# A change to a kernel

A Trainium2 kernel in raw Bass. Each change is traced through the code before it is run; then its result is given, and at the end why.

## The inputs

From the reference program:

~~~python
D_MODEL = 2048
BATCH = 1
SEQ = 256
DEPTH = 2
N_HEADS_MLA = 8
QK_NOPE_DIM = 128
QK_ROPE_DIM = 64
V_HEAD_DIM = 128
Q_LORA_RANK = 512
KV_LORA_RANK = 256
D_MLA = N_HEADS_MLA * V_HEAD_DIM
ROPE_THETA = 10000.0
Q_BLOCK = 128
POOL_WINDOWS = (2, 4, 8, 16)
N_POOL_GROUPS = 4
POOL_GROUP_DIM = 128
D_POOL = N_POOL_GROUPS * POOL_GROUP_DIM
N_CONV_HEADS = 4
CONV_HEAD_DIM = 128
D_CONV = N_CONV_HEADS * CONV_HEAD_DIM
CONV_WIDTH = 3
D_MIX = D_MLA + D_POOL + D_CONV
SPLIT_SIZES = (Q_LORA_RANK, KV_LORA_RANK, QK_ROPE_DIM, D_MLA, D_POOL, D_POOL, D_CONV, D_CONV, D_CONV, D_CONV)
D_IN_PROJ = sum(SPLIT_SIZES)
LN_EPS = 1e-5
RMS_EPS = 1e-6
DEEPNORM_ALPHA = (2 * DEPTH) ** 0.25
DEEPNORM_BETA = (8 * DEPTH) ** -0.25
DEPTH_2 = 1
HEAD_DIM = D_MODEL // 16
FOX_HEADS = 6
SWA_HEADS = 6
SWA_KV_HEADS = 2
MEM_HEADS = 4
MEM_LEN = 256
WINDOW = 128
D_FF = 5632
EPS = 1e-6
NEG_INF = -1e30
FOX_W = FOX_HEADS * HEAD_DIM
SWA_Q_W = SWA_HEADS * HEAD_DIM
MEM_W = MEM_HEADS * HEAD_DIM
def setup_inputs(seed=0):
    out = dict(first_inputs(seed))
    for name, value in second_inputs(seed + 1).items():
        if name != "x":
            out[name + "_2"] = value
    return out
def setup_inputs(seed=0):
    import zlib
    import numpy as np
    out = dict(_drawn_inputs(seed))
    spreads = {}
    factors = {'emb_ln_g': 4.604,
     'emb_ln_b': 4.037,
     'q_norm_g': 8.0,
     'kv_norm_g': 8.0,
     'pool_scale': 3.94,
     'b_out': 18.048,
     'ln_g': 3.582,
     'ln_b': 2.944,
     'ffn1_norm_2': 6.46,
     'mix_norm_2': 6.278,
     'mem_norm_2': 8.0,
     'fox_q_gain_2': 8.0,
     'fox_k_gain_2': 8.0,
     'swa_q_gain_2': 8.0,
     'swa_k_gain_2': 8.0,
     'swa_sinks_2': 31.352,
     'mem_q_gain_2': 8.0,
     'mem_k_gain_2': 8.0,
     'ffn2_norm_2': 7.394}
    for name, (base, spread) in spreads.items():
        noise = np.random.default_rng([zlib.crc32(name.encode()), seed]).standard_normal(out[name].shape)
        drawn = base * np.exp(spread * noise) if base else spread * noise
        out[name] = __import__('jax').numpy.asarray(drawn.astype(out[name].dtype))
    for name, factor in factors.items():
        out[name] = (out[name] * factor).astype(out[name].dtype)
    return out
~~~

## The kernel

This version passes the check below. Parts that the changes do not touch are left out, as marked.

~~~python
from contextlib import ExitStack
import numpy as np
import concourse.bass as bass
from concourse import mybir
F32 = mybir.dt.float32
F32R = mybir.dt.float32r
I32 = mybir.dt.int32
ALU = mybir.AluOpType
ACT = mybir.ActivationFunctionType
AX = mybir.AxisListType
P = 128
D = 2048
S = 256
KT = D // P
TB = S // P
DEPTH = 2
HEADS = 8
ROPE = 64
QLAT, KVLAT = 512, 256
KQ, KKV = QLAT // P, KVLAT // P
LATS = KQ + KKV + 1
# ... lines 22 to 28 left out
CHUNKS = 2
CT = FT // CHUNKS
HALF = CT // 2
QUAD = 32
WIDE = 6
WIDE_TILES = 4
# ... lines 35 to 61 left out
class Region:
    def __init__(self, name, slabs, pieces, tiles, groups):
        self.name, self.n, self.pieces, self.tiles, self.groups = name, slabs, pieces, tiles, groups
        self.blocks = sum(pieces)
def plan():
# ... lines 67 to 73 stand in the diff
            Region(f"in_d{layer}", 13, (8, 8), 13, 2),
            Region(f"out{layer}", KT, (8, 8), 4 * TB, 2), Region(f"mem{layer}", 4, (8, 8), 2 * TB, 2)]
    for part in (1, 2):
        if part == 2:
            regions += [Region("nat0", 8, (8, 8), 2 * TB, 2), Region("heads", 20, (8, 8), 5 * TB, 2),
# ... lines 79 to 87 left out
    for r in regions:
        r.s0, r.t0, r.g0 = s, t, g
        r.spare = int(r.name[:3] == "mem")
# ... lines 91 to 109 stand in the diff
        r.looped = r.up
        if r.looped:
            assert r.t0 % 2 == 0
            r.loop = (4, 8, 4)
        r.span = 4 if r.up else WIDE
# ... lines 115 to 126 left out
REGIONS = plan()
REG = {r.name: r for r in REGIONS}
HEADS_T0 = REG["nat0"].t0 + TB
ORDER = [r.name for r in REGIONS]
# ... lines 131 to 144 left out
SPLIT = 2
def region_of(s):
    return next(r for r in REGIONS if r.s0 <= s < r.s0 + r.n)
def released(s, piece):
    r = region_of(s)
    at = r.g0 + (s - r.s0) * r.groups
# ... lines 151 to 167 left out
def head_steps(put, n, slot, last):
    put(slot, "scores", n)
    put(slot + 1, "exps", n)
    put(slot + 2, "turn", n)
# ... lines 172 to 177 stand in the diff
MIX_ORDER = [(2, 0, 1, 3)] * DEPTH + [(0, 1, 2, 3)]
# ... lines 179 to 185 stand in the diff
                steps.setdefault((r.name, slot - first), []).append(step)
    if layer == 0:
        put(9, "tables")
# ... lines 189 to 196 left out
    for n, cut in enumerate(zip(LAT_MOVES, LAT_MOVES[1:])):
        put(8 + n, "lat_move", layer, *cut)
    put(13, "lat_split", layer)
# ... lines 200 to 207 stand in the diff
        put(24 + 2 * g if g < 3 else 31, "pool", layer, g)
        put(25 + 2 * g, "silu", layer, 8 + g, 9 + g)
        put(33 + 4 * g, "silu", layer, 12 + g, 13 + g)
        put(34 + 4 * g, "conv", layer, g)
    for slot, c in zip((44, 45), MIX_ORDER[layer]):
# ... lines 213 to 226 left out
    def put(slot, *step):
        where = (("nat0", slot) if slot < 8 else ("heads", slot - 8) if slot < 28 else ("nat1", slot - 28)
                 if slot < 32 else ("mixout", slot - 32))
        steps.setdefault(where, []).append(step)
# ... lines 231 to 239 left out
    for n, slot in enumerate((10, 11, 12, 13, 14, 15, 18, 19, 20, 21, 22, 23, 26, 27, 30, 30)):
        head_steps(put, MLA_ALL + n, slot, slot + 3 if n < FOX0 + 2 else 32)
    for slot, c in ((25, 0), (29, 1), (31, 2), (32, 3)):
# ... lines 243 to 248 left out
def ffn_steps():
# ... lines 250 to 258 left out
    def put(r, slot, *step):
        if slot >= r.n:
            r, slot = REGIONS[REGIONS.index(r) + 1], slot - r.n
        steps.setdefault((r.name, slot), []).append(step)
    for r in REGIONS:
        for e in range(r.n // WIDE if r.wide else 0):
            w, end = r.wide0 + e, WIDE * (e + 1)
            last = end == r.n
            moves = (0, 6, 11, 16) if last and r.name[-1] == "0" else (0, 3, 6, 9, 12, 16) if last and r.name[4] == "2" else (0, 4, 8, 12, 16)
# ... lines 268 to 270 left out
            if r.name == "wide11":
                for n in range(WIDE_TILES):
                    put(r, end + (4 if last else 5) + n // 2, "gain", "mix", WIDE_TILES * e + n)
                put(r, end + 5, "wide_square", e)
                put(r, end + (5 if last else 6), "wide_fold", e)
# ... lines 276 to 282 stand in the diff
    rank = {"mixv": 0, "turn": 1, "silu": 2, "exps": 2, "shift": 2, "factor": 2, "forget": 2, "square": 3, "headnorm": 3, "scores": 5}
    return {k: sorted(v, key=lambda x: rank.get(x[0], 4)) for k, v in steps.items()}
STEPS = {}
for _l in range(DEPTH):
    STEPS.update(layer_steps(_l))
# ... lines 288 to 291 left out
def build(nc, t):
    with ExitStack() as ctx:
        cursor = [(nc.sbuf_base + 31) // 32 * 32]
        def at(name, shape, dt, offset=None):
            size = int(np.prod(shape[1:])) * 4
            if offset is None:
                offset = cursor[0]
                cursor[0] += (size + 31) // 32 * 32
            return nc.alloc_sbuf_tensor_at(name, shape, dt, offset=offset)
        raw = at("raw", [P, RAW, 16 * P], F32)
        high = at("high", [P, SPLIT, 16 * P], F32R)
        low = at("low", [P, SPLIT, 16 * P], F32R)
        xs = at("xs", [P, KT, 2 * S], F32R)
# ... lines 305 to 312 left out
        KB = 1024
# ... lines 314 to 324 left out
        lat = at("lat", [P, 8, S], F32, work)
# ... lines 326 to 334 left out
        mix = at("mix", [P, KT, S], F32, work + 46 * KB)
# ... lines 336 to 347 left out
        up = at("up", [P, S], F32)
        prod = at("prod", [P, S], F32)
        unit_at = cursor[0]
        unit_silu = at("unit_silu", [P, TB, S], F32, unit_at)
# ... lines 352 to 359 stand in the diff
        stage = at("stage", [P, TB, 2 * S], F32)
        scale_b = at("scale_b", [P, 2 * S], F32)
        mem_stat = at("mem_stat", [P, 50], F32)
# ... lines 363 to 365 left out
        unit = at("unit", [P, 1], F32)
# ... lines 367 to 389 left out
        def sem(name):
            return ctx.enter_context(nc.semaphore(name))
# ... lines 392 to 396 left out
        products = sem("products")
        low_ready = sem("low_ready")
        stored = sem("stored")
# ... lines 400 to 423 left out
        unit_scaled = sem("unit_scaled")
        wide_out, wide_turned, wide_added, wide_squared, wide_folded = (
            sem(n) for n in ("wide_out", "wide_turned", "wide_added", "wide_squared", "wide_folded"))
# ... lines 427 to 432 stand in the diff
        pool_ready = sem("pool_ready")
        negmax = sem("negmax")
        scores_done, shifted, exps, probs, turns, turned_s, mixed, head_out = (
# ... lines 436 to 455 left out
        def walk(eng, slot, between, chain=None):
            for name in ORDER:
                r = REG[name]
                between(name)
                if r.looped:
                    first, span, runs = r.loop
# ... lines 462 to 496 left out
        def following(r, k, i):
            if i is not None or k + 1 < r.n:
                return r, k + 1, i
            at_ = ORDER.index(r.name) + 1
# ... lines 501 to 549 left out
        def wait_added(eng, r, kt):
# ... lines 551 to 553 left out
            else:
                eng.wait_ge(stored, r.t0 + kt - tail + 1)
        def mix_split(name):
            return {"out0": 0, "out1": 1}.get(name)
        def natural_at(r, k):
            if r.name == "nat0":
                return ((0, 0), (0, 1), (0, 2), (1, 0), (1, 1), (1, 2), (0, 3), (1, 3))[k]
# ... lines 561 to 567 stand in the diff
            if r.kind == "down":
                return [(k // 2, 2, r.g0 + 2 * k + 2, 8)] if k % 2 else []
            at_ = r.g0 + r.groups * k
            if r.kind == "uq":
                return [(3 * k + m, 0, at_ + 1 + m, 0) for m in range(3)]
# ... lines 573 to 576 left out
            group, q_ = natural_at(r, k)
# ... lines 578 to 591 left out
            if r.name[:3] == "mem" and tile >= TB:
# ... lines 593 to 597 left out
        def natural_dest(r, tile):
            if r.name == "heads" or r.name == "nat0" and tile >= TB:
                return heads_in(tile % TB)[:, :]
            if r.name[:3] == "mem":
                return (memv, stage)[tile // TB][:, tile % TB, :]
            dest = {"nat0": v_nat, "nat1": v_nat}.get(r.name, v_mla)
            c = tile // TB if r.name != "nat1" else 1
# ... lines 605 to 611 stand in the diff
                return kn[:, tile, :]
            if r.name[:4] == "in_b":
                return branch[:, 3, :] if tile % 2 == 0 else mix[:, 8 + tile // 2, :]
            if r.name[:4] in ("in_c", "in_d"):
                g, e = divmod(tile + (1 if r.name[:4] == "in_c" else 3), 4)
                return mix[:, 12 + g, :] if e == 0 else branch[:, e - 1, :]
            raise AssertionError(r.name)
        def head_spec(n):
            if n < MLA_ALL:
                h = n % HEADS
                rope = (rope_first, rope_late)[h // 4][:, h % 4, :]
                qk = [(q[:, h, :], kn[:, h, :]), (rope, key_high[:, :]), (rope, key_low[:, h // 4, :])]
                return "mla", h, qk, [v_mla[:, b, h * P:(h + 1) * P] for b in range(TB)], h
            m = n - MLA_ALL
            if m < SWA0:
                return "mem", m, [(feat[:, m, :], memk[:, m, :])], [
                    memv[:, b, m * P:(m + 1) * P] for b in range(TB)], m
            if m < FOX0:
                h = m - SWA0
                kv = h // (SWA // SWA_KV)
                return "swa", h, [(feat[:, MEM + SWA_KV + h, :], feat[:, MEM + kv, :])], [
                    v_nat[:, b, kv * P:(kv + 1) * P] for b in range(TB)], 4 + (h - 2) % SWA
            h = m - FOX0
            k_at = MEM + SWA_KV + SWA + 4 * (h // 2) + h % 2
            return "fox", h, [(feat[:, k_at + 2, :], feat[:, k_at, :])], [
                v_nat[:, b, (SWA_KV + h) * P:(SWA_KV + h + 1) * P] for b in range(TB)], 10 + h
# ... lines 638 to 645 left out
        def flat(a):
            return a.rearrange("p b s -> p (b s)")
        def pool_bank(r, g):
# ... lines 649 to 655 stand in the diff
        def lat_bank(unit, b):
            return flat(score[b][:, :, :]) if unit else acc[b][:, :]
        def lat_gain(layer, n):
# ... lines 659 to 661 left out
        def acc_of(r, T):
            if four_banks(r):
                return (acc[0][:, :], acc[1][:, :], flat(score[0][:, :, :]), flat(score[1][:, :, :]))[T % 4]
            if r.name == "mixout" and T < r.t0 + 2 or last_in(r, T) or r.name == "nat0" and T >= r.t0 + 2:
                return flat(score[T % 2][:, :, :])
            return acc[T % 2][:, :]
# ... lines 668 to 680 stand in the diff
            cut = AT["upto"][0]
            for n in range(2 * TB):
                b, w = n // 2, slice(n % 2 * D // 2, (n % 2 + 1) * D // 2)
                eng.dma_start(x_tok[:, b, w], t["x"][:, b, w]).then_inc(x_in[n], 16)
            eng.dma_start(par[:, 0:cut], t["par"][:, 0:cut]).then_inc(par_in, 16)
            def slot(r, k, i):
# ... lines 687 to 690 left out
                if i is None and s < 2:
                    for m in range(2) if s == 0 else []:
                        for n in range(2):
                            w = slice(8 * P * n, 8 * P * (n + 1))
                            eng.dma_start(raw[:, m, w], t[r.array][m, :, w]).then_inc(first_in[2 * m + n], 16)
                else:
                    w = slice(0, sum(widths_of(r, k)))
                    eng.dma_start(raw[:, s % RAW, w], t[r.array][val(r.a0 + k, 4, i), :, w]).then_inc(loaded[s % RAW], 16)
                if r.name[:4] == "in_b" and k == 1:
                    eng.wait_ge(stored, REG[f"uk{r.layer}"].t0)
# ... lines 701 to 707 stand in the diff
                    eng.wait_ge(stored, r.t0 + TB)
                    eng.dma_start(mem_b[:, :, S:2 * S], t["mem"][:, 8 * r.layer:8 * r.layer + 8, :])\
                        .then_inc(mem_in[r.layer], 16)
                if r.kind == "lat" and k == 5:
                    if r.layer:
                        eng.wait_ge(products, r.g0)
# ... lines 714 to 727 left out
        def _(eng):
# ... lines 729 to 735 left out
            def product_natural(bank_, still, hi, lo, b, start, stop):
                xh, xl = still[:, b * P:(b + 1) * P], still[:, S + b * P:S + (b + 1) * P]
                eng.matmul(bank_, xh, hi, start=start, stop=False)
                eng.matmul(bank_, xl, hi, start=False, stop=False)
                return eng.matmul(bank_, xh, lo, start=False, stop=stop)
# ... lines 741 to 748 left out
            def slot(r, k, i):
# ... lines 750 to 758 left out
                pos_ = s % SPLIT
                def piece_ready(piece):
                    eng.wait_ge((lows_a, lows_b)[piece], val(s + 1, 4, i))
# ... lines 762 to 773 stand in the diff
                        eng.wait_ge(stored, REG[f"in_c{r.layer}"].t0 + 1)
                    elif r.name == "nat0":
                        eng.wait_ge(wide_out, 2 * (r.wide0 - (tile < 2)))
                    elif r.name == "heads" and tile < 2:
                        eng.wait_ge(stored, r.t0 + tile - 3)
                    elif last_in(r, r.t0 + tile):
                        eng.wait_ge(shifted, TB * HEADS * (r.layer + 1))
                    elif r.name[:3] == "out" and tile < 2:
                        eng.wait_ge(stored, r.t0 - 1)
                    elif r.kind == "down" and tile < 2:
# ... lines 784 to 786 left out
                    elif r.name == "mixout" and tile < 4:
                        eng.wait_ge(stored, r.t0)
                    elif r.t0 + tile >= 2:
                        eng.wait_ge(stored, val(r.t0 + tile - 1, per, i))
# ... lines 791 to 796 left out
                if r.name in TOGETHER and k == 0:
                    banks = bank_free(0, 4), bank_free(1, 4)
                    order = [(b, n) for cut in ((0, 8), (8, 12), (12, KT)) for n in range(2) for b in range(*cut)]
                    for b, n in order:
                        at_ = slice(b * P, (b + 1) * P)
# ... lines 802 to 804 left out
                        if b % 4 == 0 and n == 0:
                            eng.wait_ge(mix_l, 4 * DEPTH + b // 4 + 1)
# ... lines 807 to 810 left out
                        if n:
                            if b == KT - 1:
                                last.then_inc(products, 2)
                        elif b % 8 == 7:
# ... lines 815 to 820 stand in the diff
                        unit_bank_free(r, u, i)
                    if r.wide and u == 0:
                        eng.wait_ge(hidden_done, r.hidden0 + min(4 * q_ + 4, CT))
                    if r.up and r.name[-1] == "1" and k == 3:
# ... lines 825 to 827 left out
                    for piece in range(2):
                        piece_ready(piece)
                        for b in range(TB):
                            for c in range(per):
                                row = 4 * q_ + per * piece + c
                                if b == 0 and u == 0 and i is None and split_norm(r.name):
                                    wait_split(eng, split_norm(r.name), row)
                                at_ = column_of(r, piece) + 512 * c
# ... lines 836 to 913 left out
                else:
                    group, q_ = natural_at(r, k)
                    for piece in range(2):
# ... lines 917 to 921 left out
                        for b in range(TB):
                            tile = TB * group + b
                            a = bank_free(tile, 0) if q_ == 0 and piece == 0 else bank_of(r, tile)
                            for c in range(2 * piece, 2 * piece + 2):
                                w = slice(c * 512, (c + 1) * 512)
                                kt = 4 * q_ + c
                                at_ = kt
# ... lines 929 to 1126 left out
        def _(eng):
            def split_high(piece, r, k, i):
                s = r.s0 + k
                n, at_ = widths_of(r, k)[piece], piece * widths_of(r, k)[0]
# ... lines 1131 to 1135 left out
                to = column_of(r, piece)
                eng.activation(high[:, s % SPLIT, to:to + n], raw[:, s % RAW, at_:at_ + n], ACT.Copy).then_inc((highs_a, highs_b)[piece], 1)
            def slot(r, k, i):
# ... lines 1139 to 1153 left out
                done = tiles_done(r, k, i)
                early = early_of(r, done, nxt)
                for nth, (tile, per, prod_, pper) in enumerate(done + [(None,) * 4]):
                    if nxt and nth == early:
                        split_high(0, *nxt)
                        behind, at_ = unit_behind(r, k)
# ... lines 1160 to 1163 left out
                    T = r.t0 + tile
# ... lines 1165 to 1167 left out
                    if r.kind == "pool":
                        continue
                    if T == REGIONS[-1].t0 + TAIL_TILES - 1:
# ... lines 1171 to 1177 stand in the diff
                                   scale=0.5 if r.kind == "down" else 1.0).then_inc(low_ready, 1)
                if nxt and early < 0:
                    split_high(0, *nxt)
                if last_of_unit(r, k):
                    (unit_gates if r.up else wide_copies)(r, k + 1 - r.span, i)
            def unit_gates(r, k, i):
                eng.wait_ge(unit_scaled, int(r.name[2]))
                eng.wait_ge(stored, val(r.t0 + k, 4, i))
                for b in range(TB):
                    if b == 0:
                        eng.wait_ge(unit_half, halves_till(r, k, i))
                    else:
                        eng.wait_ge(products, val(r.g0 + 2 * k + 8, 8, i))
# ... lines 1191 to 1205 left out
            def natural_out(r, k, tile, prod_):
                if r.quiet:
                    return
                T, b = r.t0 + tile, tile % TB
# ... lines 1210 to 1234 left out
            def moments(name, c):
                eng.wait_ge(shifted_by, LAYER_NORMS.index(name))
                for b in range(TB):
                    chunk_there(eng, name, c, b)
                    src = token_major(name)[:, b, 512 * c:512 * (c + 1)]
                    for m, func in enumerate((ACT.Identity, ACT.Square)):
                        at_ = 8 * m + 4 * b + c
                        accumulate(accumulations(name, 2 + 4 * c + 2 * b + m), func, src, ln_sums[:, at_:at_ + 1],
                                   bias=ln_shift[:, b:b + 1])
            def layer_norm(name, fill):
# ... lines 1245 to 1268 left out
                for j in range(KT // 2):
# ... lines 1270 to 1279 left out
                    from_ = [turn_banks[j % 4][:, m * S:(m + 1) * S] for m in range(2)]
# ... lines 1281 to 1325 left out
            def do(kind, *a):
# ... lines 1327 to 1335 left out
                elif kind == "memory":
                    for n in range(*a):
                        src, to, gain, there = memory_tile(n)
# ... lines 1339 to 1383 left out
                elif kind == "lat_norm":
                    layer, unit = a
                    r = REG[f"lat{layer}"]
                    for b in range(TB):
                        if b == 0:
                            eng.wait_ge(lat_half, 2 * layer + unit + 1)
                        else:
                            eng.wait_ge(products, r.g0 + r.groups * (7 if unit else 4))
                        accumulate(accumulations(r.name, TB * unit + b), ACT.Square, lat_bank(unit, b)[:, 0:(QLAT, KVLAT)[unit]],
                                   lat_stat[:, 0, TB * unit + b:TB * unit + b + 1])
                    eng.wait_ge(lat_var, 2 * layer + unit + 1)
                    w = slice(TB * unit, TB * unit + TB)
                    eng.activation(lat_stat[:, 2, w], lat_stat[:, 1, w], ACT.Sqrt).then_inc(lat_root, 1)
                elif kind == "lat_copy":
                    layer, unit = a
                    eng.wait_ge(lat_scaled, 2 * layer + unit + 1)
                    if not unit:
                        eng.activation(lat_tok[:, 0, 0:QLAT], lat_bank(0, 0), ACT.Copy, scale=lat_stat[:, 3, 0:1]).then_inc(lat_out, 1)
                        return
                    half = ROPE // 2
                    for b in range(TB):
                        bank_ = lat_bank(1, b)
                        eng.activation(lat_tok[:, b, QLAT:QLAT + KVLAT], bank_[:, 0:KVLAT], ACT.Copy, scale=lat_stat[:, 3, TB + b:TB + b + 1])
                        quads = lat_tok[:, b, QLAT + KVLAT:].rearrange("p (n e f) -> p n e f", e=2, f=half)
                        first, second = (bank_[:, KVLAT + half * e:KVLAT + half * (e + 1)].unsqueeze(1).to_broadcast([P, 2, half])
                                         for e in range(2))
# ... lines 1410 to 1415 stand in the diff
                    eng.wait_ge(residual_done, layer + 1)
                    for n in range(KQ + KKV):
                        eng.activation(lats[:, n, 0:S], lat[:, n, :], ACT.Copy, scale=lat_gain(layer, n)).then_inc(lat_high, 1)
                elif kind == "rope_split":
                    layer = a[0]
                    eng.wait_ge(roped, 2 * layer + 2)
                    for half, to in enumerate((rope_first, rope_late)):
                        a_ = slice(ROPE * half, ROPE * half + ROPE)
                        eng.activation(to[a_, :, :], q[a_, HEADS:, :], ACT.Copy).then_inc(rope_high, 1)
                elif kind == "silu":
                    layer, lo, hi = a
                    eng.wait_ge(stored, gate_stored(layer, hi - 1))
                    eng.activation(mix[:, lo:hi, :], mix[:, lo:hi, :], ACT.Silu).then_inc(gated, 1)
                elif kind == "normed":
# ... lines 1430 to 1432 left out
                    for b in range(TB):
                        eng.wait_ge(stored, HEADS_T0 + TB * c + b + 1)
# ... lines 1435 to 1462 left out
                elif kind == "turn":
                    n = a[0]
                    eng.wait_ge(turns, n + 1)
                    if n >= TURNED:
                        eng.wait_ge(mixed, n - TURNED + 1)
                    out_ = turned[:, n % TURNED, :, :]
                    if head_spec(n)[0] == "mem":
                        eng.activation(flat(out_), flat(turn_ps[:, :, :]), ACT.Copy).then_inc(turned_s, 1)
                    else:
                        eng.activation(out_[:, 0, :], turn_ps[:, 0, :], ACT.Copy)
                        eng.activation(out_[:, 1, P:S], turn_ps[:, 1, P:S], ACT.Copy).then_inc(turned_s, 1)
                elif kind == "mix_split":
                    layer, c = a
                    at_ = MIX_ORDER[layer].index(c)
# ... lines 1477 to 1479 left out
                    elif c == 2:
                        eng.wait_ge(stored, REG[f"in_d{layer}"].t0)
                        eng.wait_ge(scores_done, HEADS * (layer + 1))
                        eng.wait_ge(products, REG[f"in_d{layer}"].g0)
                    elif c == 3:
                        eng.wait_ge(mix_final, layer + 1)
                    else:
                        eng.wait_ge(head_out, HEADS * (layer + 1))
                    eng.activation(mixs[:, 4 * c:4 * c + 4, 0:S], mix[:, 4 * c:4 * c + 4, :], ACT.Copy).then_inc(mix_h, 1)
# ... lines 1489 to 1529 left out
        def _(eng):
            chain = Chain(eng, dve_order)
            step_ = chain.step
            def split_low(piece, r, k, i):
                s = r.s0 + k
                n, at_ = widths_of(r, k)[piece], piece * widths_of(r, k)[0]
# ... lines 1536 to 1539 left out
            def slot(r, k, i):
# ... lines 1541 to 1549 left out
                behind, at_ = unit_behind(r, k)
# ... lines 1551 to 1555 left out
                done = tiles_done(r, k, i)
# ... lines 1557 to 1573 left out
            def hidden_turn(r, k, i):
# ... lines 1575 to 1577 left out
                from_ = unit_prod[:, :, :].rearrange("p b (m j f) -> p j b m f", m=2, f=QUAD)
# ... lines 1579 to 1589 left out
            def store(r, k, i, tile, per):
# ... lines 1591 to 1612 left out
                    if r.name == "mem1" and tile >= TB:
# ... lines 1614 to 1640 left out
                elif r.kind == "pool":
                    eng.wait_ge(gated, gates_done(r.layer, 8 + tile))
                    ins = eng.scalar_tensor_tensor(out=mix[:, 8 + tile, :], in0=pool_bank(r, tile),
# ... lines 1644 to 1713 left out
            def do(kind, *a):
# ... lines 1715 to 1719 left out
                elif kind == "memory":
                    for n in range(*a):
                        src, to, gain, _ = memory_tile(n)
# ... lines 1723 to 1756 left out
                elif kind == "residual":
                    layer, c = a
                    w = slice(512 * c, 512 * (c + 1))
                    for b in range(TB):
                        ins = eng.scalar_tensor_tensor(out=x_tok[:, b, w], in0=z[:, b, w], scalar=ALPHA, in1=rows[:, 0, w],
                                                       op0=ALU.mult, op1=ALU.mult)
                    step_(ins)
                    for b in range(TB):
                        ins = eng.tensor_tensor(x_tok[:, b, w], x_tok[:, b, w], rows[:, 1, w], ALU.add)
# ... lines 1766 to 1780 left out
                elif kind == "wide_move":
                    w, first, end = a
                    eng.wait_ge(wide_out, 2 * w + 2)
                    from_ = wide_nat[:, :, :].rearrange("p b (m j f) -> p j b m f", m=WIDE_TILES, f=QUAD)
                    to = wide_turn[:, :, :].rearrange("p m (b q s) -> p q b m s", b=TB, s=QUAD)
# ... lines 1786 to 1795 left out
                elif kind == "wide_fold":
# ... lines 1797 to 1801 left out
                    ins = eng.tensor_tensor(late_moment[:, S:2 * S], late_moment[:, S:2 * S], sq[:, 0, :], ALU.add)
# ... lines 1803 to 1807 left out
                elif kind == "lat_norm":
                    layer, unit = a
                    w = slice(TB * unit, TB * unit + TB)
                    eng.wait_ge(accumulated, accumulations(f"lat{layer}", TB * unit + TB))
                    eng.tensor_scalar(lat_stat[:, 1, w], lat_stat[:, 0, w], 1.0 / (QLAT, KVLAT)[unit], RMS_EPS, ALU.mult, ALU.add)\
                        .then_inc(lat_var, 1)
                    eng.wait_ge(lat_root, 2 * layer + unit + 1)
                    eng.reciprocal(lat_stat[:, 3, w], lat_stat[:, 2, w]).then_inc(lat_scaled, 1)
                elif kind == "lat_copy":
                    layer, unit = a
                    if not unit:
                        eng.wait_ge(lat_scaled, 2 * layer + 1)
                        eng.tensor_scalar(lat_tok[:, 1, 0:QLAT], lat_bank(0, 1), lat_stat[:, 3, 1:2], None, ALU.mult)\
                            .then_inc(stored, LATS)
                elif kind == "lat_move":
                    layer, first, end = a
                    eng.wait_ge(lat_out, 2 * layer + 2)
                    eng.wait_ge(stored, REG[f"lat{layer}"].t0 + LATS)
                    from_ = lat_tok[:, :, :].rearrange("p b (m j f) -> p j b m f", m=8, f=QUAD)
                    to = lat[:, :, :].rearrange("p m (b q s) -> p q b m s", b=TB, s=QUAD)
                    for n, j in [divmod(at_, P // QUAD) for at_ in range(first, end)]:
# ... lines 1829 to 1834 stand in the diff
                        eng.wait_ge(lat_high, (KQ + KKV) * layer + n + 1)
                        ins = eng.scalar_tensor_tensor(out=lats[:, n, S:2 * S], in0=lat[:, n, :], scalar=lat_gain(layer, n),
                                                       in1=lats[:, n, 0:S].bitcast(F32), op0=ALU.mult, op1=ALU.subtract)
# ... lines 1838 to 1843 left out
                elif kind == "rope_k":
                    layer = a[0]
                    eng.wait_ge(tables, 1)
                    eng.wait_ge(lat_turned, layer + 1)
# ... lines 1848 to 1851 left out
                    for half in range(2):
                        a = slice(ROPE * half, ROPE * half + ROPE)
                        ins = eng.tensor_tensor(key_low[a, half, :], lat[a, 6, :], key_high[a, :].bitcast(F32), ALU.subtract)
                    ins.then_inc(roped, 1)
                    eng.wait_ge(roped, 2 * layer + 1)
                elif kind == "rope_q":
                    layer = a[0]
                    wide = [v[:, :].unsqueeze(1).to_broadcast([P, HEADS // 2, S]) for v in (cos, sin)]
# ... lines 1860 to 1942 left out
                elif kind == "mix_split":
# ... lines 1944 to 1946 left out
                    eng.tensor_tensor(mixs[:, w, S:2 * S], mix[:, w, :], mixs[:, w, 0:S].bitcast(F32), ALU.subtract)\
                        .then_inc(mix_l, 1)
                elif kind == "mixv":
                    n = a[0]
# ... lines 1951 to 1957 stand in the diff
                        eng.tensor_copy(mix[:, dest, :], head_ps[n % 2][:, 0:S]).then_inc(head_out, 1)
            def shifted_scores(n):
                what, h, _, _, _ = head_spec(n)
# ... lines 1961 to 1966 left out
                if what == "fox":
                    eng.wait_ge(decay_done, FOX // 2)
                    for b in range(TB):
                        w = keys_seen(what, b)
                        ins = eng.scalar_tensor_tensor(out=pr[:, b, 0:w], in0=sc[:, b, 0:w], scalar=cum[:, b, h:h + 1],
# ... lines 1972 to 1974 left out
                for b in range(TB):
                    w = keys_seen(what, b)
                    to, from_ = pr[:, b, 0:w], sc[:, b, 0:w]
                    if what == "mla":
                        ins = eng.scalar_tensor_tensor(out=to, in0=from_, scalar=MLA_SCALE, in1=causal[:, b, 0:w],
# ... lines 1980 to 1982 left out
                    elif what == "fox":
                        ins = eng.tensor_tensor(to, to, causal[:, b, 0:w], ALU.add)
                    else:
                        ins = eng.scalar_tensor_tensor(out=to, in0=dist[:, b, 0:w], scalar=-slope, in1=from_,
# ... lines 1987 to 2114 left out
        self.eng, self.sem, self.n, self.i, self.per = eng, sem, 0, None, 0
# ... lines 2116 to 2124 left out
def _tiles(w, columns=None):
# ... lines 2126 to 2128 left out
def _rows(w, per, width):
    k, n = w.shape
    a = w.reshape(k // P // per, per, P, n // width, width).transpose(3, 0, 2, 1, 4)
    return np.ascontiguousarray(a).reshape(-1, P, per * width)
# ... lines 2133 to 2136 left out
def layout(inp):
    a = {k: np.asarray(v) for k, v in inp.items()}
    arange = np.arange
    out = {}
# ... lines 2141 to 2151 stand in the diff
        keys = a["w_in"][l][:, QLAT:QLAT + KEYS].reshape(KT, P, KEYS)
        for k in range(4, 7):
            at_, n = lat_rows(k)
            lats[l, k, :, 0:2 * n * KEYS] = keys[at_:at_ + 2 * n].transpose(1, 0, 2).reshape(P, -1)
# ... lines 2156 to 2159 left out
    uq = [_tiles(a["w_uq"][l], np.concatenate([nope] + rope)) for l in range(DEPTH)]
    out["w_uq"] = np.concatenate([u.reshape(4, 3, P, QLAT).transpose(0, 2, 1, 3).reshape(4, P, 3 * QLAT) for u in uq])
    kcols = (arange(HEADS)[:, None] * 2 * P + arange(P)).ravel()
    out["w_uk"] = np.stack([_tiles(a["w_ukv"][l], kcols).transpose(1, 0, 2).reshape(P, -1) for l in range(DEPTH)])
# ... lines 2164 to 2169 left out
    for part in ("1", "2"):
# ... lines 2171 to 2178 left out
        down = a[f"ffn{part}_down_2"][0].reshape(CHUNKS, CT, P, KT // WIDE_TILES, 512)
        wide = np.zeros((CHUNKS, KT // WIDE_TILES, WIDE, P, 4, 512), np.float32)
# ... lines 2181 to 2183 left out
        wide = wide.reshape(CHUNKS, -1, P, D)
# ... lines 2185 to 2188 left out
        down = a[f"ffn{part}_down_2"][0].reshape(CHUNKS, 2, HALF, P, KT, P).transpose(0, 4, 1, 3, 2, 5)
# ... lines 2190 to 2193 left out
    nat = _rows(w[:, np.concatenate([sv, fv])], 4, 512)
# ... lines 2195 to 2198 left out
    heads = _rows(w[:, np.concatenate(order)], 4, 512)
# ... lines 2200 to 2243 left out
~~~

## The check

Each version is built for the chip and then run in the instruction-level simulator with its race detector on. The run must end, and the outputs must be finite and agree with the reference within bounds. A version can fail by a data race, a semaphore race, a deadlock, NaN or inf, wrong values, a read of memory that it has not written, or a refusal by the build. The simulator fills memory that was never written with NaN and refuses most reads of bytes that still belong to an earlier tile.

## Change 1, to the kernel above

~~~diff
--- before.py
+++ after.py
@@ -67,7 +67,8 @@
     regions = []
     for layer in range(DEPTH):
         regions += [
-            Region(f"lat{layer}", 7, (8, 8), LATS, 2), Region(f"in_a{layer}", 9, (8, 8), 9, 2), Region(f"uq{layer}", 4, (4, 8), 12, 3),
+            Region(f"lat{layer}", 7, (8, 8), LATS, 2), Region(f"gate{layer}", 8, (8, 8), 0, 2),
+            Region(f"in_a{layer}", 1, (8, 8), 1, 2), Region(f"uq{layer}", 4, (4, 8), 12, 3),
             Region(f"uk{layer}", 1, (8, 8), 8, 8), Region(f"uv{layer}", 2, (4, 4), 2 * TB, 2),
             Region(f"in_b{layer}", 8, (8, 8), 8, 2),
             Region(f"in_c{layer}", 2, (8, 8), 2, 2), Region(f"pool{layer}", 1, (2, 2), 4, 4),
@@ -91,19 +92,19 @@
         s, t, g = s + r.n, t + r.tiles + r.spare, g + r.n * r.groups
         r.l0 = lows
         r.up, r.wide = r.name[:2] == "up", r.name[:4] == "wide"
-        r.quiet = r.name[:3] == "out" or r.name == "mem1" or r.name[:4] == "pool" or r.up or r.name[:3] == "lat"
+        r.quiet = r.name[:3] == "out" or r.name == "mem1" or r.name[:4] == "pool" or r.up or r.name[:3] == "lat" or r.name[:4] == "gate"
         lows += 0 if r.quiet else r.tiles
         r.per = 2 if r.name[:3] == "mem" else 4
-        r.kind = next((k for n, k in (("up", "unit"), ("wide", "unit"), ("down", "down"), ("lat", "lat"), ("uq", "uq"), ("uk", "uk"), ("uv", "uv"),
+        r.kind = next((k for n, k in (("up", "unit"), ("wide", "unit"), ("down", "down"), ("lat", "lat"), ("gate", "gate"), ("uq", "uq"), ("uk", "uk"), ("uv", "uv"),
                                       ("pool", "pool"), ("mem", "natural"), ("nat", "natural"), ("heads", "natural"),
                                       ("out", "natural"))
                        if r.name.startswith(n)), "tile")
         r.layer = int(r.name[-1]) if r.name[-1].isdigit() else 0
-        r.array = {"in_": "w_in", "lat": "w_lat", "uq": "w_uq", "uk": "w_uk", "uv": "w_uv", "pool": "w_pool", "out": "w_out",
+        r.array = {"in_": "w_in", "lat": "w_lat", "gat": "w_gate", "uq": "w_uq", "uk": "w_uk", "uv": "w_uv", "pool": "w_pool", "out": "w_out",
                    "mem": "w_mem", "nat0": "w_first", "nat": "w_nat", "heads": "w_heads", "mixout": "w_mixout",
                    "up1": "w_up1", "up2": "w_up2", "wide1": "w_wide1", "wide2": "w_wide2", "down1": "w_down1",
                    "down2": "w_down2"}[
-                       next(n for n in ("in_", "lat", "uq", "uk", "uv", "pool", "out", "mem", "nat0", "nat", "heads",
+                       next(n for n in ("in_", "lat", "gat", "uq", "uk", "uv", "pool", "out", "mem", "nat0", "nat", "heads",
                                         "mixout", "up1", "up2", "wide1", "wide2", "down1", "down2") if r.name.startswith(n))]
         r.a0 = used.get(r.array, 0)
         used[r.array] = r.a0 + r.n
@@ -172,6 +173,7 @@
     put(last, "mixv", n)
 MLA_ALL = DEPTH * HEADS
 LAT_MOVES = (0, 3, 6, 10, 13, 16)
+GATE_MOVES = {13: 2, 14: 2, 15: 6, 16: 1, 17: 2, 18: 3}, {18: 1, 19: 3, 20: 2, 22: 1, 26: 1, 28: 4, 29: 1, 30: 3}
 SWA0, FOX0 = 4, 10
 PAIRS = ["mem_q", "mem_q", "swa_k", "swa_q", "swa_q", "swa_q", "fox_k", "fox_q", "fox_k", "fox_q", "fox_k", "fox_q"]
 SCORES_FIRST = [("scores", MLA_ALL + n) for n in (2, 3, 5, 6, 8, 9, 11)]
@@ -179,7 +181,7 @@
 def layer_steps(layer):
     steps = {}
     def put(slot, *step):
-        for name, first in (("lat", 0), ("in_a", LATS), ("uq", 16), ("uk", 20), ("uv", 21), ("in_b", 23), ("in_c", 31),
+        for name, first in (("lat", 0), ("gate", LATS), ("in_a", LATS + 8), ("uq", 16), ("uk", 20), ("uv", 21), ("in_b", 23), ("in_c", 31),
                             ("pool", 33), ("in_d", 34), ("out", 48)):
             r = REG[f"{name}{layer}"]
             if first <= slot < first + r.n:
@@ -200,8 +202,13 @@
     put(14, "rope_k", layer)
     put(23, "rope_q", layer)
     put(24, "rope_split", layer)
-    put(12, "silu", layer, 0, 4)
-    put(24, "silu", layer, 4, 8)
+    put(11, "gate_out", layer, 0)
+    put(15, "gate_out", layer, 1)
+    for unit, moves in enumerate(GATE_MOVES):
+        done = 0
+        for slot, n in moves.items():
+            put(slot, "gate_move", layer, unit, done, done + n)
+            done += n
     for h, slot in enumerate((25, 27, 29, 31, 35, 37, 39, 41)):
         head_steps(put, layer * HEADS + h, slot, slot + 4)
     for g in range(GROUPS):
@@ -276,7 +283,6 @@
     return steps
 TURNED_OVER = {("mixout", 2)}
 for _l in range(DEPTH):
-    TURNED_OVER |= {(f"in_a{_l}", 3)}
     TURNED_OVER |= {(f"in_b{_l}", k) for k in (1, 3, 5, 7)}
     TURNED_OVER |= {(f"in_d{_l}", k) for k in (0, 2, 4, 6, 8, 10)}
 def in_order(steps):
@@ -352,8 +358,10 @@
         unit_prod = at("unit_prod", [P, TB, S], F32, unit_at + 2 * KB)
         unit_turn = at("unit_turn", [P, 2, S], F32, unit_at + 4 * KB)
         wide_nat = at("wide_nat", [P, TB, 512], F32, unit_at + 6 * KB)
+        gate_first = at("gate_first", [P, TB, 4 * P], F32, cursor[0])
         prob = at("prob", [P, 2, TB, S], F32)
         lat_tok = at("lat_tok", [P, TB, 8 * P], F32, cursor[0])
+        gate_second = at("gate_second", [P, TB, 4 * P], F32, cursor[0] + 4 * KB)
         turned = at("turned", [P, TURNED, TB, S], F32)
         assert cursor[0] == memh_at + 16 * KB
         scale_a = at("scale_a", [P, 2 * S], F32)
@@ -427,6 +435,7 @@
         lat_half, lat_var, lat_root, lat_scaled, lat_out, lat_turned, lat_high, lat_ready = (
             sem(n) for n in ("lat_half", "lat_var", "lat_root", "lat_scaled", "lat_out", "lat_turned", "lat_high",
                              "lat_ready"))
+        gate_half, gate_out, gate_moved = sem("gate_half"), sem("gate_out"), sem("gate_moved")
         swapped = sem("swapped")
         roped, rope_high, rope_low = sem("roped"), sem("rope_high"), sem("rope_low")
         gated = sem("gated")
@@ -561,7 +570,7 @@
             return divmod(k, r.per)
         def tiles_done(r, k, i):
             T = r.t0
-            if r.kind in ("unit", "lat"):
+            if r.kind in ("unit", "lat", "gate"):
                 return []
             if r.kind == "tile":
                 return [(k, 4, r.g0 + 2 * k + 2, 8)]
@@ -605,7 +614,7 @@
             return dest[:, tile % TB, 512 * c:512 * (c + 1)]
         def tile_dest(r, tile):
             if r.name[:4] == "in_a":
-                return mix[:, 12 if tile == 8 else tile, :]
+                return mix[:, 12, :]
             if r.kind == "uq":
                 return q[:, tile, :]
             if r.kind == "uk":
@@ -649,7 +658,7 @@
             return (sums, acc[(r.t0 + 1) % 2])[g // 2][:, S * (g % 2):S * (g % 2) + S]
         def conv_tile(layer, n):
             if n == 0:
-                return REG[f"in_a{layer}"].t0 + 8
+                return REG[f"in_a{layer}"].t0
             return REG[f"in_c{layer}"].t0 + n - 1 if n < 3 else REG[f"in_d{layer}"].t0 + n - 3
         def last_in(r, T):
             return r.name[:4] == "in_d" and T == r.t0 + r.tiles - 1
@@ -668,13 +677,11 @@
         def lowsum_of(r, T):
             return (prod, up)[T % 2][:, :] if four_banks(r) and T % 4 >= 2 else lowsum[:, T % 2, :]
         def gate_stored(layer, tile):
-            if tile < 8:
-                return REG[f"in_a{layer}"].t0 + tile + 1
             if tile < 12:
                 return REG[f"in_b{layer}"].t0 + 2 * (tile - 8) + 2
             return conv_tile(layer, 4 * (tile - 12)) + 1
         def gates_done(layer, tile):
-            return 10 * layer + (tile // 4 + 1 if tile < 8 else tile - 5)
+            return 8 * layer + tile - 7
         block = ctx.enter_context(nc.Block())
         @block.sync
         def _(eng):
@@ -701,7 +708,7 @@
                     for a in range(0, P, ROPE // 2):
                         b = a ^ (ROPE // 2)
                         eng.dma_start(rope_b[a:a + ROPE // 2, :, :], q[b:b + ROPE // 2, HEADS:, :]).then_inc(swapped, 16)
-                if r.name == "in_a0" and k == 7:
+                if r.name == "gate0" and k == 7:
                     eng.wait_ge(residual_done, 1)
                     eng.dma_start(mem_tok[:, :, :], t["mem_tok"]).then_inc(mem_tok_in, 16)
                 if r.name[:3] == "out" and k == 8:
@@ -762,12 +769,11 @@
                 def bank_free(tile, per):
                     if r.name[:3] == "mem" and tile >= TB:
                         eng.wait_ge(turned_s, HEADS * (r.layer + 1))
-                    elif r.name[:4] == "in_a" and tile < 2:
-                        eng.wait_ge(lat_out, 2 * r.layer + 1)
-                        eng.wait_ge(stored, r.t0)
+                    elif r.name[:4] == "in_a":
+                        eng.wait_ge(gate_out, 4 * r.layer + TB)
                     elif four_banks(r):
-                        eng.wait_ge(stored, max(r.t0 + tile - 3, REG[f"in_a{r.layer}"].t0 + 8 + (r.t0 + tile) % 2))
-                        eng.wait_ge(lat_out, 2 * r.layer + 2)
+                        eng.wait_ge(stored, max(r.t0 + tile - 3, REG[f"in_a{r.layer}"].t0 + (r.t0 + tile) % 2))
+                        eng.wait_ge(gate_out, 4 * r.layer + (2 * TB if (r.t0 + tile) % 4 >= 2 else TB))
                     elif r.name[:4] == "in_b" and tile < 2:
                         eng.wait_ge(stored, r.t0 + tile - 3)
                     elif r.name[:4] == "in_d" and tile == 0:
@@ -815,6 +821,22 @@
                             last.then_inc(products, 1)
                 elif r.kind == "lat":
                     latents(r, k)
+                elif r.kind == "gate":
+                    unit, q_ = divmod(k, 4)
+                    if q_ == 0:
+                        eng.wait_ge(lat_out, 2 * r.layer + unit + 1)
+                        eng.wait_ge(stored, REG[f"in_a{r.layer}"].t0)
+                    for piece in range(2):
+                        piece_ready(piece)
+                        for b in range(TB):
+                            for c in range(2):
+                                row = 4 * q_ + 2 * piece + c
+                                w = slice(1024 * piece + 512 * c, 1024 * piece + 512 * c + 512)
+                                last = product_natural(lat_bank(unit, b), xs[:, row, :], high[:, pos_, w], low[:, pos_, w], b,
+                                                       row == 0, row == KT - 1)
+                            if b == 0 and row == KT - 1:
+                                last.then_inc(gate_half, 1)
+                        last.then_inc(products, 1)
                 elif r.kind == "unit":
                     u, q_ = divmod(k, r.span)
                     if q_ == 0:
@@ -1171,7 +1193,7 @@
                         continue
                     eng.wait_ge(products, val(prod_, pper, i))
                     if four_banks(r):
-                        eng.wait_ge(stored, max(T - 3, REG[f"in_a{r.layer}"].t0 + 8 + T % 2))
+                        eng.wait_ge(stored, max(T - 3, REG[f"in_a{r.layer}"].t0 + T % 2))
                     elif T >= 2:
                         eng.wait_ge(stored, val(T - 1, per, i))
                     eng.activation(lowsum_of(r, T), acc_of(r, T)[:, S:2 * S], ACT.Copy,
@@ -1410,6 +1432,17 @@
                         for n, e, from_ in ((0, 0, first), (0, 1, second), (2, 0, second), (2, 1, first)):
                             ins = eng.activation(quads[:, n:n + 2, e, :], from_, ACT.Copy)
                     ins.then_inc(lat_out, 1)
+                elif kind == "gate_out":
+                    layer, unit = a
+                    r = REG[f"gate{layer}"]
+                    if unit:
+                        eng.wait_ge(lat_turned, layer + 1)
+                    for b in range(TB):
+                        if b == 0:
+                            eng.wait_ge(gate_half, 2 * layer + unit + 1)
+                        else:
+                            eng.wait_ge(products, r.g0 + r.groups * 4 * (unit + 1))
+                        eng.activation((gate_first, gate_second)[unit][:, b, :], lat_bank(unit, b), ACT.Silu).then_inc(gate_out, 1)
                 elif kind == "lat_split":
                     layer = a[0]
                     eng.wait_ge(lat_turned, layer + 1)
@@ -1829,6 +1862,15 @@
                         ins = eng.transpose(to[QUAD * j:QUAD * (j + 1), n, :, :, :], from_[QUAD * n:QUAD * (n + 1), j, :, :, :])
                     if end == (P // QUAD) ** 2:
                         ins.then_inc(lat_turned, 1)
+                elif kind == "gate_move":
+                    layer, unit, first, end = a
+                    eng.wait_ge(gate_out, 4 * layer + TB * (unit + 1))
+                    from_ = (gate_first, gate_second)[unit][:, :, :].rearrange("p b (m j f) -> p j b m f", m=4, f=QUAD)
+                    to = mix[:, 4 * unit:4 * unit + 4, :].rearrange("p m (b q s) -> p q b m s", b=TB, s=QUAD)
+                    for n, j in [divmod(at_, P // QUAD) for at_ in range(first, end)]:
+                        ins = eng.transpose(to[QUAD * j:QUAD * (j + 1), n, :, :, :], from_[QUAD * n:QUAD * (n + 1), j, :, :, :])
+                    if end == (P // QUAD) ** 2:
+                        ins.then_inc(gate_moved, 1)
                 elif kind == "lat_split":
                     layer = a[0]
                     for n in range(KQ + KKV):
@@ -1951,7 +1993,7 @@
                     what, h, _, _, dest = head_spec(n)
                     eng.wait_ge(mixed, n + 1)
                     if what == "mla":
-                        eng.wait_ge(gated, gates_done(n // HEADS, dest))
+                        eng.wait_ge(gate_moved, 2 * (n // HEADS) + dest // 4 + 1)
                         eng.tensor_tensor(mix[:, dest, :], head_ps[n % 2][:, 0:S], mix[:, dest, :], ALU.mult)\
                             .then_inc(head_out, 1)
                     else:
@@ -2141,11 +2183,11 @@
     starts = dict(zip(("q", "kv", "kr", "g", "p", "gp", "ch", "cb", "cc", "gc"),
                       np.cumsum([0, QLAT, KVLAT, ROPE, 1024, 512, 512, 512, 512, 512])))
     half = ROPE // 2
-    first = [starts["g"] + arange(1024)]
     pools, convs = ([starts[n] + g * P + arange(P) for g in range(GROUPS) for n in names]
                     for names in (("p", "gp"), ("gc", "ch", "cc", "cb")))
-    columns = np.concatenate(first + convs[:1] + pools + convs[1:])
+    columns = np.concatenate(convs[:1] + pools + convs[1:])
     out["w_in"] = np.concatenate([_tiles(a["w_in"][l], columns) for l in range(DEPTH)])
+    out["w_gate"] = np.concatenate([_rows(a["w_in"][l][:, starts["g"]:starts["g"] + 1024], 4, 512) for l in range(DEPTH)])
     lats = np.zeros((DEPTH, 7, P, D), np.float32)
     for l in range(DEPTH):
         lats[l, 0:4] = _rows(a["w_in"][l][:, 0:QLAT], 4, QLAT)
~~~

### Trace

1. The hunks, in order.
- Regions: `in_a` (9 slabs, 9 tiles) becomes `gate` (8 slabs, 0 tiles, 2 groups) plus `in_a` (1 slab, 1 tile).
- `gate` becomes quiet, gets its own kind, and reads array `w_gate`.
- `GATE_MOVES` is added; `layer_steps` maps gate to slots 7..14 and in_a to 15. Two `silu` steps become `gate_out` and `gate_move`. `TURNED_OVER` loses in_a.
- SBUF: `gate_first` lies over `prob`, `gate_second` over `lat_tok` +4 KiB.
- Semaphores `gate_half`, `gate_out`, `gate_moved` are added.
- `tiles_done`, `tile_dest`, `conv_tile`, `gate_stored`, `gates_done` are renumbered.
- The mem_tok DMA moves to gate0 k 7.
- PE: `bank_free` waits change and a gate branch appears. ACT: the lowsum wait and `gate_out`. DVE: `gate_move` and the wait in mixv.
- Layout: `w_in` loses 8 tiles per layer; `w_gate` is added.

2. Numbering. lat0.t0 is 0, gate has 0 tiles, so in_a0.t0 is 7 and uq0.t0 is 8 (formerly 16). A layer loses 8 tiles, so T%2 and T%4 are unchanged everywhere. Products: old in_a had 9*2 = 18; now 16 + 2 = 18. A layer now has 7+1+12+8+4+8+2+4+13+8+4+1 = 72 tiles, so in_a1.t0 is 79, again 3 mod 4. Counts agree.

3. Weights. `_rows(w, 4, 512)` on [2048, 1024] gives order (column block 2, row block 4, P, 4, 512), hence 8 slabs of [128, 2048], block major. PE uses `unit, q_ = divmod(k, 4)`, `row = 4 * q_ + 2 * piece + c`, columns `1024 * piece + 512 * c`. k = 0 gives rows 0..3 of unit 0; k = 5 gives rows 4..7 of unit 1; k = 7 gives rows 12..15. Start is at row 0 and stop at row 15. `product_natural` issues three matmuls into a [128, 512] fp32 bank, exactly 2 KiB. `w_in` begins with `convs[:1]`, matching the single in_a tile at mix[:, 12]. Declaration of the DRAM tensors and `column_of` are left out.

4. Do gate matmuls overwrite live latents? Unit 0 uses acc[0], acc[1]. ACT reads acc[0] and increments `lat_out`; DVE reads acc[1] and increments `stored` by LATS. PE waits for `lat_out` 2*layer+1 and `stored` in_a.t0 (7, and 79 in layer 1). Unit 1 uses the score banks and waits for `lat_out` 2*layer+2, placed on the last copy of both. Both evacuations are covered.

5. `gate_half` is incremented once per unit, on b = 0 at row 15: totals 1, 2, then 3, 4. ACT waits for 2*layer+unit+1 for b = 0, and for products g0 + 8 or g0 + 16 for b = 1; PE increments products after each piece, 8 per unit. ACT reading acc[0] meets PE writing acc[1], a different bank. The increments sit on matmuls, which the Trainium skill says complete in program order.

6. Bank reuse. `gate_out` rises 2 per unit, 4 per layer. In_a (T = 7, acc[1]) waits for 4*layer+2, releasing both acc banks. Uq, if it is the four-bank region (definition left out): T = 8, acc[0], waits for stored 7 and gate_out 2; T = 9, acc[1], waits for stored 8, the in_a tile; T = 10, 11 in score banks wait for gate_out 4. Removing `lat_out` 2*layer+2 here loses nothing, since unit 1 had to pass it. The lowsum wait with T%2 becomes 7 or 8: T = 9 needs the in_a tile stored, and T = 8 is the first user of lowsum[0]; in layer 1, T = 80 follows a lowsum[0] whose user was stored before the lat stage. The replaced waits hold.

7. Could the waits form a cycle? ACT `gate_out` 0 at slot 11 needs slabs 7..10; unit 1 at slot 15 needs slabs 11..14 and `lat_turned`, from DVE slot 12. PE at slot 15 needs only gate_out 2. DVE at slot 13 needs gate_out 2 from slot 11; at slot 18 it needs 4 from slot 15. Each of these dependencies points to an earlier slot. Exact placement of the splits is left out.

8. Gated counts. A layer now has 8 silu steps: tiles 8..11 at slots 25, 27, 29, 31, tiles 12..15 at 33, 37, 41, 45. `gates_done` is 8*layer + tile - 7: 1..8, then 9..16. `gate_stored` for 12 is in_a.t0 + 1. No off-by-one.

9. Moves. First: 2+2+6+1+2+3 = 16. Second: 1+3+2+1+1+4+1+3 = 16. Token block n, feature block j goes to partitions 32j, token quadrant n, the same mapping as lat_move with m = 4. The last move increments `gate_moved`; mixv waits for 2*layer + dest//4 + 1. Head 0 mixes at slot 29, after unit 0 ends at 18; head 4 at 39, after unit 1 ends at 30. Heads 0..3 read mix tiles 0..3 and heads 4..7 tiles 4..7, each with a completed wait.

10. Space and `gate_first`. `gate_first` is 2*512*4 = 4096 bytes; `prob` is 2*2*256*4 = 4096. Neither new tensor advances the cursor. ACT writes it at slot 11; DVE reads until slot 18. The next head scores at slot 25, with the prob rewrite by DVE and ACT behind it. In layer 1 the earlier prob readers are PE transposes, and ACT's own `turn` waited for `turns` of head 7 first. Closed.

11. `gate_second`. Bytes 4..8 KiB of lat_tok are its b = 1 half. ACT writes them after `eng.wait_ge(lat_turned, layer + 1)`, so the DVE moves have read them. The same bytes are turned[2], turned[3] if TURNED is 4 (left out; each entry is 2 KiB). Does ACT's `turn` for head 2 overwrite them too soon? Head 2: scores 29, exps 30, turn 31. DVE's last gate move is at slot 30. ACT waits for `turns`, which depends through PE on DVE's probs. If DVE signals probs inside exps at slot 30, rank 2, the gate_move of rank 4 follows that signal, so probs alone would not order it. PE and ACT at slot 31 also depend on DVE's low splits and stores, whose place in the slot is left out, as is the meaning of `TURNED_OVER` for (in_b, 7). No printed line proves the race and none fully closes it.

12. mix[0:8] is now written at slots 13..30 rather than 7..14 on; layer 0's reads by `mix_split` preceded lat1. The mem_tok DMA keeps global slot 14. Three semaphores are a small addition.

13. Weighing: weights, counts, banks and the lat_tok overlay agree with the printed lines. The riskiest access is ACT's turned[2] write at slot 31 against DVE's gate_second reads ending at slot 30. The schedule stops those moves one slot before that write, and the ACT wait for `turns` closes most of the distance. The forecast is a pass, with a data race as the remaining risk.

Verdict before the run: it passes the check (chance of passing: 69 in 100).

### Result

The version failed with a data race.

~~~text
RaceCondition: Single-core race (core 0)
WRITE(turned_101) without proper synchronization with prior op READ(gate_second_100) which is DVE instruction #281, but this WRITE is only synchronized with DVE instructions through #280.
Prior Instruction I-17144 : DVE StreamTranspose wait:S[gate_out]>=4 out=[dt.float32@mix_79_set+132192:[[4096, 32], [128, 2], [256, 4], [1, 32]]] in=[dt.float32@gate_second_100_set+98336:[[1024, 32], [128, 8], [1, 32]]] 
Current Instruction I-12985 : ACT Activation wait:S[turns]>=3 out=[dt.float32@turned_101_set+1024:[[2048, 128], [1, 256]]] in=[dt.float32@turn_ps_set:[[512, 128], [1, 256]], 0, 1, 0] func=ActivationFunctionType.Copy 
~~~

## Trying a fix

Step 11 found this fault. The READ, DVE #281, takes `gate_second` at 96 * 1024 + 32, so n = 3, j = 1: move 13, the first of three at slot 30. `wait:S[turns]>=3` is head 2's turn; its WRITE at +1024 is `turned[2]`. ACT needs `gate_moved` before that write.

~~~diff
--- before.py
+++ after.py
@@ -1499,4 +1499,6 @@
                     if n >= TURNED:
                         eng.wait_ge(mixed, n - TURNED + 1)
+                    if n < MLA_ALL and n % HEADS == 2:
+                        eng.wait_ge(gate_moved, 2 * (n // HEADS) + 2)
                     out_ = turned[:, n % TURNED, :, :]
                     if head_spec(n)[0] == "mem":
~~~

The last of the 16 moves of unit 1 raises `gate_moved` to 2 in layer 0 and 4 in layer 1, so head 2's turn follows every read of `gate_second`; head 3's turn comes later on ACT. The moves end at slot 30 and the turn stands at slot 31, so no cycle is visible. `gate_first` is overwritten first by DVE itself. The remaining risk is a fault in layer 1 or in left-out overlays that this race hid; a pass is more likely. Chance of passing: 82 in 100.

The patched version passed the check.

The pass confirms the missing order between DVE's moves and ACT's write; a chip run was not made. The patch cures the fault: each move reads both token blocks, so the wait for the last move is needed before `turned[2]`, and heads 3 and 11 follow in ACT's queue. It gives up the overlap of that turn, and of what follows it in ACT's queue, with unfinished moves. Ending `GATE_MOVES` at slot 29 may be another place to mend, untested: it would rest on a signal in DVE's `exps` step, which is left out.

## Why change 1 failed

The deciding rule, from the Trainium skill's architecture overview, is that engines are ordered only by semaphores, and unsynced access to the same memory is a real hazard. Before the change, `lat_tok` was the older tenant of these bytes, and ACT's earlier `eng.wait_ge(lat_turned, layer + 1)` protected it. A chip could transpose overwritten gates (not run).

The trace in hindsight. Step 11 reached the exact pair and even wrote that "probs alone would not order it". It then left the question open on unseen low splits and stores. Step 13 went wrong: "The schedule stops those moves one slot before that write, and the ACT wait for `turns` closes most of the distance". Slot numbers order instructions within one engine's queue. They order nothing between DVE and ACT.

The printed code offered the test. `turn` waits only for `turns` and, from head TURNED on, for `mixed`, and the failing version waits for `gate_moved` only in `mixv`. With `rank` placing `exps` ahead of `gate_move` in slot 30, a DVE signal sent inside `exps` comes before the last three moves, and no printed line carries a later DVE signal to that write. Any TURNED of at least 3 gives the overlap, so its exact value was not needed.

Layer 1's counterpart, head 10, was not visited; its `mixed` wait for 7 (the message's row of 2048 elements makes TURNED 4) does not cover the moves either. The patched version covers both layers with one condition. The recounts of tiles, products and moves stand.

To carry over. When a new buffer shares bytes with one that another engine later rewrites, find a signal that the reader raises on its last read of the new buffer or on a later compute instruction, and follow it, directly or through other engines' waits, to the write. A one-slot gap, or a signal the reader sent before that read, is no order.
